# A change to a kernel

A Trainium2 kernel in Tile. Each change is traced through the code before it is run; then its result is given, and at the end why.

## The inputs

From the reference program:

~~~python
D_MODEL = 1024
BATCH = 1
SEQ = 512
DEPTH = 2
N_META = 16
MIX_WIDTH = D_MODEL
FOX_WIDTH = MIX_WIDTH // 2
RET_WIDTH = MIX_WIDTH - FOX_WIDTH
FOX_HEAD_DIM = 64
FOX_HEADS = FOX_WIDTH // FOX_HEAD_DIM
RET_HEADS = 4
RET_HEAD_DIM = RET_WIDTH // RET_HEADS
D_FF = -(-8 * D_MODEL // (3 * 256)) * 256
BLOCK_Q = 128
RET_CHUNK = 128
ROPE_BASE = 10000.0
EPS = 1e-6
FGATE_BIAS_MEAN = 3.0
RET_LOG_GAMMA = tuple(math.log(1.0 - 2.0 ** (-5 - h)) for h in range(RET_HEADS))
IN_SIZES = (FOX_WIDTH, FOX_WIDTH, FOX_WIDTH, FOX_HEADS, RET_WIDTH, RET_WIDTH, RET_WIDTH, RET_WIDTH)
IN_COLS = sum(IN_SIZES)
SPLIT_POINTS = tuple(int(v) for v in np.cumsum(IN_SIZES)[:-1])
kernel_name = "hymba_fox_retnet_hybrid"
_drawn_inputs = setup_inputs
def setup_inputs(seed: int = 0) -> dict:
    key = jax.random.key(seed)
    ks = jax.random.split(key, 12)
    f32 = jnp.float32
    x = jax.random.normal(ks[0], (BATCH, SEQ, D_MODEL), f32)
    meta_tokens = jax.random.normal(ks[1], (N_META, D_MODEL), f32)
    attn_norm = 1.0 + 0.02 * jax.random.normal(ks[2], (DEPTH, D_MODEL), f32)
    w_in = jax.random.normal(ks[3], (DEPTH, D_MODEL, IN_COLS), f32) * D_MODEL ** -0.5
    b_fgate = FGATE_BIAS_MEAN + 0.5 * jax.random.normal(ks[4], (DEPTH, FOX_HEADS), f32)
    ret_gn = 1.0 + 0.02 * jax.random.normal(ks[5], (DEPTH, RET_WIDTH), f32)
    w_out = jax.random.normal(ks[6], (DEPTH, MIX_WIDTH, D_MODEL), f32) * MIX_WIDTH ** -0.5
    ffn_norm = 1.0 + 0.02 * jax.random.normal(ks[7], (DEPTH, D_MODEL), f32)
    w_gate = jax.random.normal(ks[8], (DEPTH, D_MODEL, D_FF), f32) * D_MODEL ** -0.5
    w_up = jax.random.normal(ks[9], (DEPTH, D_MODEL, D_FF), f32) * D_MODEL ** -0.5
    w_down = jax.random.normal(ks[10], (DEPTH, D_FF, D_MODEL), f32) * D_FF ** -0.5
    final_norm = 1.0 + 0.02 * jax.random.normal(ks[11], (D_MODEL,), f32)
    return {"x": x, "meta_tokens": meta_tokens, "attn_norm": attn_norm, "w_in": w_in,
            "b_fgate": b_fgate, "ret_gn": ret_gn, "w_out": w_out, "ffn_norm": ffn_norm,
            "w_gate": w_gate, "w_up": w_up, "w_down": w_down, "final_norm": final_norm}
def setup_inputs(seed=0):
    import zlib
    import numpy as np
    out = dict(_drawn_inputs(seed))
    spreads = {}
    factors = {'ret_gn': 4.224, 'ffn_norm': 2.727, 'final_norm': 2.824}
    for name, (base, spread) in spreads.items():
        noise = np.random.default_rng([zlib.crc32(name.encode()), seed]).standard_normal(out[name].shape)
        drawn = base * np.exp(spread * noise) if base else spread * noise
        out[name] = __import__('jax').numpy.asarray(drawn.astype(out[name].dtype))
    for name, factor in factors.items():
        out[name] = (out[name] * factor).astype(out[name].dtype)
    return out
~~~

## The kernel

This version passes the check below. Parts that the changes do not touch are left out, as marked.

~~~python
import math
from contextlib import ExitStack
import numpy as np
import concourse.bass as bass
import concourse.tile as tile
from concourse import mybir
from concourse._compat import with_exitstack
F32 = mybir.dt.float32
F32R = mybir.dt.float32r
AF = mybir.ActivationFunctionType
ALU = mybir.AluOpType
D = 1024
NK = D // 128
SEQ = 512
META = 16
T = SEQ + META
DEPTH = 2
FH = 8
FP = FH // 2
RH = 4
DFF = 2816
NF = DFF // 128
ROUNDS = ((0, 3), (3, 7), (7, 11), (11, 15), (15, 19), (19, 22))
PLAIN = 2
HB = NK // 2
EPS = 1e-6
NBLK = SEQ // 128
TP = 128 * (NBLK + 1)
GAMMA = tuple(1.0 - 2.0 ** (-5 - h) for h in range(RH))
NEG = -1.0e30
HALF = T // 2
PSTEP = 416
@with_exitstack
def hybrid_kernel(ctx, tc, x_t, w_in, w_fl, w_out, w_gate, w_up, w_down, vecs, b_fg, rope, decay, mask, ident, out_t):
    nc = tc.nc
    const = ctx.enter_context(tc.tile_pool(name="const", bufs=1))
    state = ctx.enter_context(tc.tile_pool(name="state", bufs=1))
    wp = ctx.enter_context(tc.tile_pool(name="wp", bufs=2))
    tmp = ctx.enter_context(tc.tile_pool(name="tmp", bufs=2))
    psd = ctx.enter_context(tc.tile_pool(name="psd", bufs=2, space=bass.MemoryType.PSUM))
    psa = ctx.enter_context(tc.tile_pool(name="psa", bufs=4, space=bass.MemoryType.PSUM))
    h = [state.tile([128, T], F32, name=f"h{k}") for k in range(NK)]
    idt = const.tile([128, 128], F32, name="idt")
    msk = const.tile([128, T], F32, name="msk")
    pick = const.tile([32 + FH, FH], F32, name="pick")
    vec = const.tile([128, vecs.shape[1]], F32, name="vec")
    nc.scalar.dma_start(vec, vecs)
    bfg = const.tile([FH, DEPTH], F32, name="bfg")
    ones = const.tile([128, 128], F32R, name="ones")
    nc.vector.memset(ones.bitcast(F32), 1.0)
    wide = tmp.tile([128, T], F32R, name="wide", tag="sg", bufs=1)[:, 0:512]
    nc.vector.memset(wide.bitcast(F32), 1.0)
    epsc = const.tile([128, 1], F32, name="epsc")
    nc.vector.memset(epsc, EPS)
    onec = const.tile([128, 1], F32, name="onec")
    nc.vector.memset(onec, 1.0)
    nc.gpsimd.memset(msk[:, 0:T - 128], 0.0)
    p_tiles, t_tiles, pm_tiles, v_tiles, end_tiles, q_tiles, k_tiles, f_tiles = [], [], [], [], [], [], [], []
    rot = {"pm": 0}
    phase = {}
    def enter(name):
        if phase:
            phase["cm"].__exit__(None, None, None)
            phase.clear()
        if name:
            phase["cm"] = tc.tile_pool(name=name, bufs=1, reuse_waits="tile")
            phase[name] = phase["cm"].__enter__()
    def enter_att(l):
        enter("att")
        q_tiles[:] = [phase["att"].tile([128, T], F32R, name=f"qo{s}") for s in range(2)]
        k_tiles[:] = [phase["att"].tile([128, T], F32R, name=f"kc{s}") for s in range(2)]
        f_tiles[:] = [phase["att"].tile([32 + FH, T], F32R, name="fs")]
# ... lines 73 to 77 left out
        p_tiles[:] = [phase["att"].tile([128, PSTEP * NBLK + 128], F32, name="pr")]
        zero(l, ends(p_tiles[0])[96:128, :, META:2 * META])
        v_tiles[:] = [phase["att"].tile([128, TP], F32, name=f"pd{i}") for i in range(2)]
        for t in v_tiles:
            zero(l, t[:, T:TP])
        t_tiles[:] = [phase["att"].tile([128, NBLK + 1, T], F32R, name=f"pt{i}") for i in "hl"]
# ... lines 84 to 87 left out
        pm_tiles[:] = [phase["att"].tile([32, 32], F32, name=f"pm{i}") for i in range(2)] if l == 0 else []
        for t in pm_tiles:
            zero(l, t)
        end_tiles[:] = [phase["att"].tile([128, META], F32R, name=f"re{i}") for i in range(2)]
        for t in end_tiles:
            zero(l, t.bitcast(F32))
    def ends(t):
        return t.rearrange("p (n c) -> p n c", c=2 * META)[:, 4::(PSTEP + 128) // (2 * META)]
    def corners(t):
        return t.rearrange("p j c -> p (j c)").rearrange("p (n c) -> p n c", c=META)[:, ::(T + 128) // META]
    def repeat(vt, c0, n, at):
        nc.scalar.copy(vt[:, at:at + 32 * n].rearrange("p (n c) -> p n c", c=32)[:, :, 0:META],
                       vt[:, c0:c0 + META].unsqueeze(1).broadcast_to([128, n, META]))
    def zero(l, t):
        nc.gpsimd.memset(t, 0.0)
    def take(lst, key):
        t = lst[rot[key] % len(lst)]
        rot[key] += 1
        return t
    def sv(t, real, p0=0, p1=128):
        if real:
            return t[p0:p1, META:T]
        return t[p0:p1, 0:T].rearrange("p (a b) -> p a b", a=2)
    def pv(ps, real, p0=0, p1=128):
        if real:
            return ps[p0:p1, 0, 0:SEQ]
        return ps[p0:p1, :, 0:HALF]
    def pieces(real):
        if real:
            return [(META, T)]
        return [(0, HALF), (HALF, T)]
    def vcol(c):
        return vec[:, c:c + 1]
    def split(hi, lo, src, pinned=False):
        pin(nc.scalar.copy(hi, src), pinned)
        pin(nc.vector.tensor_sub(lo, src, hi.bitcast(F32)), pinned)
    jobs = []
    later = set()
    def fetch(j):
        job = jobs[j]
        if "load" in job:
            job["load"]()
        elif "raw" not in job:
            n = job["src"].shape[1]
            job["raw"] = wp.tile([128, NK, 128], F32, name="raw", tag="raw", bufs=3)
            if j > 1:
                nc.sync.dma_start(job["raw"], job["src"]) if n == NK else \
                    nc.sync.dma_start(job["raw"][:, 0:n], job["src"])
    def wring(tag):
        pool = phase["ffn"] if tag[0] == "f" else wp
        return pool.tile([128, NK, 128], F32R, name=tag, tag=tag, bufs=2 if tag[0] == "f" else 3)
    def convert(j, upto=NK, pinned=False):
        if j >= len(jobs):
            return
        job = jobs[j]
        fetch(j)
        if "make" in job:
            if "w" not in job:
                n = job["n"]
                hi, lo = (wring(job["ring"] + p) for p in ("whi", "wlo"))
# ... lines 148 to 150 left out
        n = job["src"].shape[1]
        if "w" not in job:
            job["w"] = job["own"]() if job["own"] else \
                [(NK, *[wring(i) for i in ("whi", "wlo")])]
            job["split"] = 0
        sub = nc.gpsimd.tensor_sub if job["pool"] else nc.vector.tensor_sub
        while job["split"] < min(n, upto):
            c0 = job["split"]
            c1 = min(n, c0 + (2 if j < 2 and c0 < 4 else 4))
            size, hi, lo = job["w"][c0 // job["w"][0][0]]
            o = c0 % size
# ... lines 162 to 167 left out
            job["split"] = c1
    def dense_steps(src, parts, pool=False, banks=False, ahead=(1, 4), own=None, wait=None, far=False):
        j = len(jobs)
        jobs.append({"src": src, "pool": pool, "own": own})
        def chunk(k0, k, n, xs, cols, ps, done):
            def go():
                convert(j)
                if k == 0:
                    t = [psum_a() for _ in cols] if banks else psum()
                    ps.append(t)
                    ps.append(t if banks else [t[:, b] for b in range(2)])
                size = jobs[j]["w"][0][0]
                _, hi, lo = jobs[j]["w"][(k0 + k) // size]
                wk = (k0 + k) % size
                xh, xl = xs(k)
                for i, (w, x) in enumerate(((hi, xh), (hi, xl), (lo, xh))):
                    for b, (c0, c1) in enumerate(cols):
                        nc.tensor.matmul(ps[1][b][:, 0:c1 - c0], w[:, wk, :], x[:, c0:c1],
                                         start=(k == 0 and i == 0), stop=(k == n - 1 and i == 2))
                if k == n - 1:
                    done(ps[0]) if wait is None else wait.append((ps[0], done))
                for half, at_step in enumerate(ahead):
                    if k0 + k == at_step:
                        convert(j + 1, 4 * half + 4)
                        if far:
                            convert(j + 2, 4 * half + 4)
            return go
        steps = []
        for k0, xs, n, cols, done in parts:
            ps = []
            steps += [chunk(k0, k, n, xs, cols, ps, done) for k in range(n)]
        return steps
    def run(steps):
        for f in steps:
            f()
    def late(f):
        later.add(f)
        return f
    def spread(steps, a, b):
        d = (b - a) / max(len(steps) - 1, 1)
        return [(a + (i + (0.8 if f in later else 0)) * d, f) for i, f in enumerate(steps)]
    def merge(base, *placed):
        todo = sorted((p for group in placed for p in group), key=lambda p: p[0])
        out = []
        for i, f in enumerate(base):
            while todo and todo[0][0] <= i:
                out.append(todo.pop(0)[1])
            out.append(f)
        return out + [f for _, f in todo]
    def psum():
        return psd.tile([128, 2, 512], F32, name="psd", tag="psd")
    def psum_a():
        return psa.tile([128, 512], F32, name="psa", tag="psa")
# ... lines 221 to 223 left out
    def tt(name, dt=F32):
        tag, bufs = tags[name]
        return tmp.tile([128, T], dt, name=name, tag=tag, bufs=bufs)
    def at(tag, dt=F32R, shape=(128, T), bufs=None):
        return phase["att"].tile(list(shape), dt, name=tag, tag=tag, bufs=bufs)
    def fft(tag, dt=F32R, shape=(128, T), bufs=None):
        return phase["ffn"].tile(list(shape), dt, name=tag, tag=tag, bufs=bufs)
    def col_parts(src, cols, pinned=False):
        c_all = slice(cols[0][0], cols[-1][1])
        sh = tt("sqh", F32R)
        sl = tt("sql", F32R)
        split(sh[:, c_all], sl[:, c_all], src[:, c_all], pinned)
        return sh, sl
    def first_rounding(st):
        c = slice(0, T)
        sh, sl = st["parts"] = tt("sqh", F32R), tt("sql", F32R)
        st["rounding"] = pin(nc.scalar.copy(sh[:, c], st["acc"][:, c])).ins
        pin(nc.vector.tensor_sub(sl[:, c], st["acc"][:, c], sh[:, c].bitcast(F32)))
    def col_rstd(parts, n, cols, rname, pinned=False, aside=False):
        c_all = slice(cols[0][0], cols[-1][1])
        views = [psum_a()[:, 0:c1 - c0] for c0, c1 in cols]
# ... lines 245 to 263 left out
    RSC = -1.0 / (2.0 * D)
    FULL = ((0, HALF), (HALF, T))
    REAL = ((META, T),)
    def pin(f, pinned=True):
        if pinned:
            tc.keep_in_program_order(f)
        return f
    def scale_split(st, gcol, cols, then=None):
        c = slice(cols[0][0], cols[-1][1])
        st["x"] = []
        for k in range(NK):
            xh = state.tile([128, T], F32R, name=f"xh{k}", tag=f"xh{k}")
            xl = state.tile([128, T], F32R, name=f"xl{k}", tag=f"xl{k}")
# ... lines 277 to 282 left out
            if then and k in then:
                then[k]()
    def squares(st, cols, pinned=False, att=True):
        c = slice(cols[0][0], cols[-1][1])
        acc = tt("ss")
# ... lines 288 to 302 left out
        with ExitStack() if att else tc.high_priority():
            st["parts"] = col_parts(acc, cols)
    def rstd(st, cols, rname="R", pinned=False):
        st["R"] = col_rstd(st["parts"], D, cols, rname, pinned)
    def mix_tile(i):
        return at(f"mxh{i}"), at(f"mxl{i}")
    V_ATTN, V_FFN, V_FIN, V_GN = 0, 2 * NK, 4 * NK, 5 * NK
    ROWS = ((0, 64), (64, 128))
    def load_gates(l, st):
        st["wfr"] = wp.tile([128, NK, FH], F32, name="wfr", tag="wfr", bufs=1)
        nc.sync.dma_start(st["wfr"], w_fl[l])
    def gate_weights(l, st, pinned=False):
        st["wf"] = [at(f"mx{p}2", shape=(128, HB, 128)) for p in "hl"]
        for i, wf in enumerate(st["wf"]):
            nc.gpsimd.memset(wf.bitcast(F32), 0.0)
            split(wf[:, :, 0:FH], wf[:, :, 32:32 + FH], st["wfr"][:, HB * i:HB * i + HB], pinned)
# ... lines 319 to 341 left out
    def forget_sums(l, st):
        z = st["z"]
        z2 = tt("z2")[0:FH]
        with ExitStack() if l else tc.high_priority():
            nc.vector.scalar_tensor_tensor(z, z, RSC, st["R"][0:FH, :], ALU.mult, ALU.mult)
            nc.scalar.activation(z2, z, AF.Abs, bias=bfg[:, l:l + 1])
            nc.scalar.activation(z2, z2, AF.Exp, scale=-1.0)
            nc.scalar.activation(z2, z2, AF.Ln, bias=onec[0:FH])
            nc.vector.tensor_scalar(z, z, bfg[:, l:l + 1], 0.0, ALU.add, ALU.min)
            nc.vector.tensor_tensor_scan(z2, z2, z, 0.0, ALU.add, ALU.subtract)
            nc.scalar.copy(f_tiles[0][0:FH], z2)
            nc.vector.tensor_sub(f_tiles[0][32:32 + FH], z2, f_tiles[0][0:FH].bitcast(F32))
    LOGS = "natural_log_exp_and_others"
    ROOTS = "abs_reciprocal_sqrt_and_small"
    def silu(t, then=None):
        nc.scalar.activation(t, t, AF.Silu)
        if then:
            tc.keep_in_program_order(nc.scalar.preload_act_table_set(then))
    def transpose_into(src, offs):
        out = []
        for j0 in range(0, len(offs), 4):
            grp = offs[j0:j0 + 4]
            ps = psum_a()
            for j, o in enumerate(grp):
                nc.tensor.transpose(ps[:, 128 * j:128 * j + 128], src[:, o:o + 128], idt)
            out.append((j0, len(grp), ps[:, 0:128 * len(grp)].rearrange("p (j q) -> p j q", j=len(grp))))
        return out
    def fox_dense(l, g, ly, real, st):
        QC = REAL if real else FULL
# ... lines 371 to 406 left out
        def v_done(ps):
            vt = v_tiles[0]
            for t, (c0, c1) in zip(ps, FULL):
                nc.vector.scalar_tensor_tensor(vt[:, c0:c1], t[:, 0:c1 - c0], RSC, ly["R"][:, c0:c1],
                                               ALU.mult, ALU.mult)
            repeat(vt, SEQ, 1, SEQ + 32)
            if not real:
                repeat(vt, 0, 2, SEQ + 64)
            st["vt"] = vt
        def own():
            return [(HB, *[at(f"mx{p}{i}", shape=(128, HB, 128)) for p in "hl"]) for i in range(2)]
        return [dense_steps(w_in[l, 3 * g + i], [(0, lambda k: ly["x"][k], NK, c, f)], g > 0 or (i == 2 and not first), i == 2,
                            ((), (6, 6))[i] if first and i < 2 else (1, 4), own if first and i == 2 else None, ly["wait"] if first and i < 2 else None)
                for i, (c, f) in enumerate(((QC, q_done), (FULL, k_done), (FULL, v_done)))]
    def fox_steps(g, st, ly, real):
# ... lines 422 to 424 left out
        def values():
            st["v"] = [at(f"vv{s}", shape=(128, 5, 128)) for s in range(2)]
            for j0, n, p3 in transpose_into(st["vt"], KOFF):
                for s in range(2):
                    v = st["v"][s][:, j0:j0 + n]
                    a0, a1 = ROWS[s]
                    b0, b1 = ROWS[1 - s]
                    nc.scalar.copy(v[:, :, a0:a1], p3[:, :, a0:a1])
                    nc.vector.tensor_sub(v[:, :, b0:b1], p3[:, :, a0:a1], v[:, :, a0:a1].bitcast(F32))
            st["mt"] = at("mixt", F32)
        def span(b):
            nq = META if b < 0 else 128
            nk = META if b < 0 else META + 128 * (b + 1)
            return nq, nk, (0 if b < 0 else META + 128 * b)
        def scores(s, b):
# ... lines 440 to 445 left out
            for c0, c1 in segs:
# ... lines 447 to 450 left out
                nm = tmp.tile([128, 1], F32, name="nmax", tag="nmax", bufs=6)
# ... lines 452 to 458 left out
            if b < 0:
                rsum = tmp.tile([META, 1], F32, name="rsum", tag="rsum", bufs=4)
            else:
                if (s, b) == (0, 0):
                    st["sums"] = tmp.tile([128, NBLK, 2], F32, name="sums", tag="sums")
# ... lines 464 to 477 left out
        def normalise():
            if "open" in info:
                pr, rs = info.pop("open")
                nc.vector.reciprocal(rs, rs)
                nc.vector.tensor_scalar_mul(pr, pr, rs)
# ... lines 483 to 528 left out
        steps = []
        n = len(todo)
        lag = 3
        for i in range(n + lag):
# ... lines 533 to 536 left out
            if i >= lag:
# ... lines 538 to 540 left out
                steps.append(lambda a=(s, b): turn(*a))
        steps.append(lambda: product(1))
        cut = len(steps) - lag - 1
        return steps[:cut], steps[cut:]
    KOFF = (0, 128, 256, 384, SEQ)
    KLEN = (128, 128, 128, 128, META)
    def ret_dense(l, hd, ly, real, st, which, other):
        QC = REAL if real else FULL
        def rope_done(nm, rl):
            def go(ps):
                xsw = tt("xsw")
                nc.scalar.copy(sv(xsw, rl, 0, 64), pv(ps, rl, 64, 128))
                nc.scalar.copy(sv(xsw, rl, 64, 128), pv(ps, rl, 0, 64))
                nc.vector.tensor_mul(sv(xsw, rl), sv(xsw, rl), sv(ly["sr"], rl))
                t1 = tt("tq")
                nc.vector.tensor_mul(sv(t1, rl), pv(ps, rl), sv(ly["cr"], rl))
                nc.vector.tensor_add(sv(t1, rl), sv(t1, rl), sv(xsw, rl))
                th = at(nm + "h")
                tl = at(nm + "l")
                split(sv(th, rl), sv(tl, rl), sv(t1, rl))
                st[nm] = (th, tl)
            return go
        def v_done(ps):
            vr = v_tiles[1]
            nc.vector.scalar_tensor_tensor(sv(vr, False), pv(ps, False), RSC, sv(ly["R"], False), ALU.mult, ALU.mult)
            repeat(vr, SEQ, 2, SEQ + 32)
            st["vr"] = vr
        def g_done(ps):
            sg = tt("sg")
            nc.vector.scalar_tensor_tensor(sv(sg, real), pv(ps, real), RSC, sv(ly["R"], real), ALU.mult, ALU.mult)
            st["sg"] = sg
            if hd > 1:
                with tc.issue_after(other["rounded"]) if hd == 2 else ExitStack():
                    silu(sv(sg, real), LOGS)
                return
            u, v = sv(tt("ge"), real), sv(at("gr", F32), real)
            x = sv(sg, real)
            nc.vector.tensor_scalar_max(u, x, -80.0)
            nc.scalar.activation(u, u, AF.Exp, scale=-1.0)
            nc.scalar.activation(v, u, AF.Ln, bias=onec)
            nc.scalar.activation(v, v, AF.Exp, scale=-1.0)
            st["open"] = u, v, x
        base = 3 * FP + 4 * hd
        job = {"q": (0, QC, rope_done("rq", real)), "k": (1, FULL, rope_done("rk", False)),
               "v": (2, FULL, v_done), "g": (3, QC, g_done)}
        return sum([dense_steps(w_in[l, base + job[c][0]], [(0, lambda k: ly["x"][k], NK, job[c][1], job[c][2])], True)
                    for c in which], [])
    def ret_steps(l, hd, st, real):
        QC = REAL if real else FULL
        qlo = META if real else 0
        kept = {}
        def values():
            vh = at("rvh", shape=(128, 5, 128))
            vl = at("rvl", shape=(128, 5, 128))
            mean = tmp.tile([128, 5, 1], F32, name="mean", tag="mean")
# ... lines 596 to 608 left out
        def q_start(j):
            return max(qlo, KOFF[j] if j < 4 else SEQ)
        def scores(grp):
# ... lines 612 to 621 left out
            for j in grp:
# ... lines 623 to 626 left out
                for c0, c1 in (((0, HALF), (HALF, n)) if n > 512 else ((0, n),)):
                    if ps is None or n > 512:
                        ps = psum_a()
                    off = used if len(grp) > 1 else 0
                    sc = ps[0:kn, off:off + c1 - c0]
                    ko = KOFF[j]
                    for i, (a, b) in enumerate(((kh, qh), (kh, ql), (kl, qh))):
                        nc.tensor.matmul(sc, a[:, ko:ko + kn], b[:, q0 + c0:q0 + c1], start=(i == 0), stop=(i == 2))
                    reads.append((kn, slice(used + c0, used + c1), sc, slice(d0 + c0, d0 + c1)))
                kept[j] = (used, grp[0])
                used += n
# ... lines 638 to 641 left out
            full = used if kn == 128 else used - n
            with tc.high_priority() if hd == RH - 1 and grp[0] == 2 else ExitStack():
                st["rounded"] = nc.scalar.copy(sh[:, 0:full], sd[:, 0:full]).ins
                nc.vector.tensor_sub(sl[:, 0:full], sd[:, 0:full], sh[:, 0:full].bitcast(F32))
# ... lines 646 to 653 left out
        def product(grp):
# ... lines 655 to 659 left out
            for j in grp:
                used, g0 = kept[j]
                q0 = q_start(j)
                qa = max(q0, META)
                sh, sl = kept["t", g0]
                if j == 4:
                    nc.tensor.matmul(po[:, SEQ - META:SEQ], vh[:, 4, :], kept["e"], start=False, stop=True)
                else:
                    for i, (a, b) in enumerate(((vh, sh), (vh, sl), (vl, sh))):
                        nc.tensor.matmul(po[:, qa - META:SEQ], a[:, j, :], b[:, used + qa - q0:used + T - q0],
                                         start=(j == 0 and i == 0), stop=False)
                if j == 0 and not real:
                    pm = psum_a()
                    for i, (a, b) in enumerate(((vh, sh), (vh, sl), (vl, sh))):
                        nc.tensor.matmul(pm[:, 0:META], a[:, 0, :], b[:, 0:META], start=(i == 0), stop=(i == 2))
                    nc.scalar.copy(d[:, 0:META], pm[:, 0:META])
                if j == 4:
# ... lines 677 to 687 left out
                    with tc.high_priority():
                        st["parts"] = col_parts(sq, QC)
        def weigh():
            if "open" in st:
                u, v, x = st.pop("open")
                tc.keep_in_program_order(nc.vector.scalar_tensor_tensor(u, u, 1.0, v, ALU.add, ALU.mult))
                nc.vector.scalar_tensor_tensor(v, u, 2.0, v, ALU.subtract, ALU.mult)
                nc.vector.tensor_mul(x, x, v)
            d, sg = st["d"], st["sg"]
            nc.vector.tensor_mul(sv(d, real), sv(d, real), sv(sg, real))
        def head_norm():
            d = st["d"]
            r = col_rstd(st["parts"], 128, QC, "r", aside=hd == 2 and not real)
            gn = tmp.tile([128, 1], F32, name="gn", tag="gn")
            nc.vector.tensor_scalar_mul(gn, vcol(V_GN + l * RH + hd), (1.0 if hd < 2 else -1.0) / 256.0)
            nc.vector.scalar_tensor_tensor(sv(d, real), sv(d, real), gn, sv(r, real), ALU.mult, ALU.mult)
        def gate():
            d = st["d"]
            mh, ml = mix_tile(2 * (hd % 2) + 1)
            split(sv(mh, real), sv(ml, real), sv(d, real))
            st["mix"] = (mh, ml)
        G = ((0,), (1,), (2, 3, 4))
        return [values] + [lambda g=g: scores(g) for g in G] + [lambda g=g: product(g) for g in G] + [weigh, head_norm, gate]
    def add_h(m, real):
        def go(ps):
            if isinstance(ps, list):
                for t, (c0, c1) in zip(ps, REAL if real else FULL):
                    nc.vector.tensor_add(h[m][:, c0:c1], t[:, 0:c1 - c0], h[m][:, c0:c1])
            else:
                with tc.high_priority():
                    nc.vector.tensor_add(sv(h[m], real), pv(ps, real), sv(h[m], real))
        return go
    def out_proj(l, rnd, mix, real):
        cols = REAL if real else FULL
        xs = lambda k: mix[k]["mix"]
        return sum([dense_steps(w_out[l, rnd, m2], [(4 * s, xs, 4, cols, add_h(2 * m2 + s, real)) for s in range(2)],
                                rnd == 0 or m2 < 2, rnd == 1 and m2 == 1, far=rnd == 1 and m2 == 3) for m2 in range(NK // 2)], [])
    def ffn(l, st, real, last):
        QC = REAL if real else FULL
        t0 = META if real else 0
        w = (T - t0) // 2
        HC = ((t0, t0 + w), (t0 + w, T))
        xs = lambda k: st["x"][k]
        sgs, acts = {}, {}
        held = []
        def two(t):
            return t[:, t0:T].rearrange("p (a b) -> p a b", a=2)
        def act_tile(f):
            return fft(f"ah{f % 8}"), fft(f"al{f % 8}")
        def g_done(f):
            def go(ps):
                sg = tt("sg")
                if isinstance(ps, list):
                    for v, (c0, c1) in zip(ps, QC):
                        nc.vector.scalar_tensor_tensor(sg[:, c0:c1], v[:, 0:c1 - c0], RSC, st["R"][:, c0:c1],
                                                       ALU.mult, ALU.mult)
                else:
                    nc.vector.scalar_tensor_tensor(sv(sg, real), pv(ps, real), RSC, sv(st["R"], real), ALU.mult, ALU.mult)
                silu(sv(sg, real))
                sgs[f] = sg
            return go
        def u_done(f):
            def go(ps):
                u = tt("tq")
                nc.vector.scalar_tensor_tensor(sv(u, real), pv(ps, real), RSC, sv(st["R"], real), ALU.mult, ALU.mult)
                nc.vector.tensor_mul(sv(u, real), sv(u, real), sv(sgs[f], real))
                fh, fl = act_tile(f)
                split(sv(fh, real), sv(fl, real), sv(u, real))
                acts[f] = (fh, fl)
            return go
        def x_forms(k):
            def go():
                if k == 0:
                    st["t"] = [[fft(f"t{p}{i}", shape=(128, 2, 4, w)) for p in "hl"] for i in range(2)]
                s = fft("S", F32, (128, 6, w), 2)
                a, b = ((h[k][:, c0:c1], h[HB + k][:, c0:c1]) for c0, c1 in HC)
                g0, g1 = vcol(V_FFN + l * NK + k), vcol(V_FFN + l * NK + HB + k)
                with tc.issue_after(st["scaled"].ins) if real else ExitStack():
                    nc.scalar.activation(s[:, 0:2], two(h[k]), AF.Copy, scale=g0)
                nc.vector.tensor_sub(s[:, 2], s[:, 1], s[:, 0])
                for i in range(2):
                    nc.vector.scalar_tensor_tensor(s[:, 3 + i], b[1], g1, s[:, 1 + i], ALU.mult, ALU.subtract)
                nc.vector.scalar_tensor_tensor(s[:, 5], a[1], g1, s[:, 4], ALU.mult, ALU.subtract)
                th, tl = (t[:, k % 2] for t in st["t"][k // 2])
                split(th, tl, s[:, 2:6])
            return go
        def t_form(i):
            return lambda k: [t[:, k % 2, i] for t in st["t"][k // 2]]
        def x_block(row, col):
            c0, c1 = HC[col]
            return lambda k: [t[:, c0:c1] for t in st["x"][HB * row + k]]
        def add_job(**job):
            job["ring"] = "f" if len(jobs) % 2 else ""
            jobs.append(job)
            return len(jobs) - 1
        def need(j):
            for i in range(j, min(j + 3, len(jobs))):
                if i <= j or "make" in jobs[i]:
                    convert(i)
        def splits(hi, lo, src):
            nc.scalar.copy(hi, src)
            nc.vector.tensor_sub(lo, src, hi.bitcast(F32))
        def product(j, o, x, bank, fresh, final, n=HB, done=None):
            def chunk(k):
                def go():
                    if k == 0:
                        need(j)
                    _, hi, lo = jobs[j]["w"][0]
                    xh, xl = x(k)
                    for i, (a, b) in enumerate(((hi, xh), (hi, xl), (lo, xh))):
                        nc.tensor.matmul(bank()[:, 0:b.shape[-1]], a[:, o + k, :], b, start=(fresh and k == 0 and i == 0),
                                         stop=(k == n - 1 and i == 2), skip_group_check=not (fresh and final))
                    if k == n - 1 and done:
                        done()
                return go
            return [chunk(k) for k in range(n)]
        class Unit:
            def __init__(self, f):
                self.f = f
                self.t = {}
                self.w1 = add_job(load=self.load, make=self.make1, n=NK)
            def rest(self):
                self.w2 = add_job(load=self.load, make=self.make2, n=NK)
                self.w3 = add_job(load=self.load, make=self.make3, n=NK)
            def last(self):
                self.w4 = add_job(load=self.load, make=self.make4, n=HB)
            def load(self):
                if "a" not in self.t:
                    for n, src, pool, tag, bufs in (("a", w_gate, wp, "raw", 3), ("b", w_up, phase["ffn"], "fraw", 2)):
                        self.t[n] = pool.tile([128, NK, 128], F32, name=tag, tag=tag, bufs=bufs)
                        nc.sync.dma_start(self.t[n], src[l, self.f])
            def make1(self, hi, lo):
                splits(hi, lo, self.t["a"])
            def make2(self, hi, lo):
                a, b = self.t["a"], self.t["b"]
                s = self.t["s"] = fft("S", F32, (128, NK, 128), 2)
                nc.vector.tensor_add(s[:, HB:NK], b[:, 0:HB], b[:, HB:NK])
                nc.vector.tensor_sub(s[:, 0:HB], s[:, HB:NK], a[:, 0:HB])
                splits(hi, lo, s)
            def make3(self, hi, lo):
                a, b = self.t["a"], self.t["b"]
                nc.vector.tensor_sub(b[:, 0:HB], a[:, 0:HB], b[:, 0:HB])
                splits(hi, lo, b)
            def make4(self, hi, lo):
                a, s = self.t["a"], self.t["s"]
                nc.vector.tensor_sub(a[:, HB:NK], a[:, HB:NK], s[:, 0:HB])
                splits(hi, lo, a[:, HB:NK])
            def bank(self, n):
                def go():
                    if n not in self.t:
                        if n == "x":
                            self.t["x"] = psum_a()
                        else:
                            ps = self.t["zy"] = psum()
                            self.t["z"], self.t["y"] = ps[:, 0], ps[:, 1]
                    return self.t[n]
                return go
            def keep(self, i):
                def go():
                    if i == 0:
                        self.t["e"] = fft("e", F32, (128, 3, w), 2)
                    with tc.high_priority():
                        nc.scalar.copy(self.t["e"][:, i], self.t["x"][:, 0:w])
                        if i == 2:
                            e3 = self.t["e"][:, 2]
                            nc.vector.tensor_add(e3, self.t["y"][:, 0:w], e3)
                return go
            def done(self):
# ... lines 856 to 860 left out
                nc.vector.scalar_tensor_tensor(sg[:, c], sg[:, c], RSC, st["R"][:, c], ALU.mult, ALU.mult)
                silu(sg[:, c], None if self.f < NF - 1 else ROOTS if last else LOGS)
                u = tt("tq")
                nc.vector.scalar_tensor_tensor(u[:, c], sg[:, c], RSC, st["R"][:, c], ALU.mult, ALU.mult)
# ... lines 865 to 869 left out
                acts[self.f] = (fh, fl)
            def head(self):
                x, y, z = (self.bank(n) for n in "xyz")
                return (product(self.w1, 0, x_block(0, 0), x, True, False, done=self.keep(0))
                        + product(self.w1, HB, x_block(1, 0), z, True, True))
            def middle(self):
                x, y = (self.bank(n) for n in "xy")
                return (product(self.w2, 0, t_form(2), x, False, False, done=self.keep(1))
                        + product(self.w2, HB, t_form(0), y, True, False)
                        + product(self.w3, 0, t_form(1), x, False, False, done=self.keep(2)))
            def tail(self):
                x, y = (self.bank(n) for n in "xy")
                return (product(self.w3, HB, t_form(3), x, False, True)
                        + product(self.w4, 0, x_block(1, 1), y, False, True, done=self.done))
        def down_job(p, f0, f1):
            n = f1 - f0
            t = {}
            def load():
                if t:
                    return
                t["r"] = wp.tile([128, NK, 128], F32, name="raw", tag="raw", bufs=3)
                for s in range(2):
                    nc.sync.dma_start(t["r"][:, s * n:s * n + n], w_down[l, 2 * p + s, :, f0:f1])
            return add_job(load=load, make=lambda hi, lo: splits(hi, lo, t["r"][:, 0:2 * n]), n=2 * n)
        def down(j, s, m, f0, f1, banks):
            n = f1 - f0
            ps = []
            def chunk(k):
                def go():
                    if k == 0:
                        need(j)
                        ps.append([psum_a() for _ in HC] if banks else psum())
                    t = ps[0] if banks else [ps[0][:, b] for b in range(2)]
                    cols = QC if real and not banks else HC
                    _, hi, lo = jobs[j]["w"][0]
                    fh, fl = acts[f0 + k]
                    for i, (a, b) in enumerate(((hi, fh), (hi, fl), (lo, fh))):
                        for v, (c0, c1) in zip(t, cols):
                            nc.tensor.matmul(v[:, 0:c1 - c0], a[:, s * n + k, :], b[:, c0:c1],
                                             start=(k == 0 and i == 0), stop=(k == n - 1 and i == 2))
                    if k == n - 1:
                        if banks:
                            for v, (c0, c1) in zip(t, HC):
                                nc.vector.tensor_add(h[m][:, c0:c1], v[:, 0:c1 - c0], h[m][:, c0:c1])
                        else:
                            nc.vector.tensor_add(sv(h[m], real), pv(ps[0], real), sv(h[m], real))
                return go
            return [chunk(k) for k in range(n)]
        steps = []
        tails = []
        fills = []
        for r, (f0, f1) in enumerate(ROUNDS):
            for f in range(f0, f1):
                if f < PLAIN:
                    steps += dense_steps(w_gate[l, f], [(0, xs, NK, QC, g_done(f) if f else held.append)], banks=f == 1, far=f == 0)
                    steps += dense_steps(w_up[l, f], [(0, xs, NK, QC, u_done(f))])
                    continue
                u = Unit(f)
                steps += u.head()
                for v in tails:
                    v.last()
                    steps += v.tail()
                tails = []
                u.rest()
                steps += u.middle()
                if fills:
                    p, g0, g1 = fills.pop(0)
                    j = down_job(p, g0, g1)
                    steps += down(j, 0, 2 * p, g0, g1, not real)
                    u.last()
                    steps += u.tail()
                    steps += down(j, 1, 2 * p + 1, g0, g1, False)
                else:
                    tails = [u]
            for p, g0, g1 in fills:
                j = down_job(p, g0, g1)
                for s in range(2):
                    steps += down(j, s, 2 * p + s, g0, g1, False)
            fills = [(p, f0, f1) for p in range(NK // 2)]
        n = f1 - f0
        js = [down_job(p, f0, f1) for p, _, _ in fills]
        if not last:
            for p in range(NK // 2):
                for s in range(2):
                    steps += down(js[p], s, 2 * p + s, f0, f1, False)
        else:
            PA, PB = (t0, t0 + 272), (t0 + 272, T)
            ca, cb = slice(*PA), slice(*PB)
            na, nb = PA[1] - PA[0], PB[1] - PB[0]
            fin = {}
            def add_part(m, c0, c1, bank):
                def go():
                    f = nc.vector.tensor_add(h[m][:, c0:c1], bank()[:, 0:c1 - c0], h[m][:, c0:c1])
                    if c0 > t0:
                        pin(f)
                return go
            rnd = []
            for c0, c1 in (PA, PB):
                for m in range(NK):
                    ps = []
                    def bank(ps=ps):
                        if not ps:
                            ps.append(psum_a())
                        return ps[0]
                    rnd += product(js[m // 2], m % 2 * n, lambda k, c0=c0, c1=c1: [t[:, c0:c1] for t in acts[f0 + k]],
                                   bank, True, True, n, add_part(m, c0, c1, bank))
            def scale_a(m):
                nc.scalar.activation(fin["ya"][m // HB][:, m % HB], h[m][:, ca], AF.Copy, scale=gf[:, m:m + 1])
            def scale_b(*ms):
                for m in ms:
                    pin(nc.scalar.activation(fin["yb"][:, m], h[m][:, cb], AF.Copy, scale=gf[:, m:m + 1]))
            def square_b(m):
                if m == 0:
                    t = fft("S", F32, (128, 6, w), 2)
                    fin["one"] = [t[:, i, 0:nb] for i in range(3)]
                    fin["acc"], fin["rb"], fin["tb"] = (t[:, i, 0:nb] for i in range(3, 6))
                    d = fin["acc"]
                elif m < NK - 3:
                    fin["sq", m] = d = tt("sq")[:, 0:nb]
                else:
                    d = fin["one"][m - NK + 3]
                pin(nc.scalar.activation(d, h[m][:, cb], AF.Square))
            def sum_b(m):
                pin(nc.vector.tensor_add(fin["acc"], fin["acc"], fin["sq", m]))
            def out(y, r, k, c0, c1):
                pair = r.unsqueeze(1).broadcast_to([128, 2, c1 - c0])
                pin(nc.vector.tensor_mul(y, y, pair))
                nc.sync.dma_start(out_t[k:k + 2, :, c0 - META:c1 - META].rearrange("k p c -> p k c"), y)
            def out_a(k):
                out(fin["ya"][k // HB][:, k % HB:k % HB + 2], fin["ra"], k, *PA)
            def out_b(k):
                out(fin["yb"][:, k:k + 2], fin["rb"], k, *PB)
            def root(r, v):
                pin(nc.scalar.activation(r, v, AF.Abs_reciprocal_sqrt, bias=epsc, scale=1.0 / D))
            def newton(i, r, v, a):
                if i == 0:
                    pin(nc.vector.tensor_mul(a, r, r))
                elif i == 1:
                    pin(nc.vector.scalar_tensor_tensor(a, v, D * EPS, a, ALU.add, ALU.mult))
                else:
                    pin(nc.vector.scalar_tensor_tensor(r, a, 3.0 * D, r, ALU.subtract, ALU.mult))
            def sums(v, parts):
                for i, t in enumerate(parts):
                    nc.tensor.matmul(v, ones if t.dtype == F32R else ones.bitcast(F32), t, start=(i == 0), stop=(i == len(parts) - 1))
# ... lines 1014 to 1026 left out
            def after_0():
                hi, lo, acc = fin["a"]
                pin(nc.vector.tensor_sub(lo, acc, hi.bitcast(F32)))
                square_b(0)
            def after_1():
                square_b(1)
            def after_2():
                fin["va"] = psum_a()[:, 0:na]
                sums(fin["va"], fin["a"][0:2])
                fin["ra"], fin["ta"] = (fft("e", F32, (128, T), 2)[:, 0:na] for _ in range(2))
                root(fin["ra"], fin["va"])
                sum_b(1)
                square_b(2)
            def after_3():
                for i in range(3):
                    newton(i, fin["ra"], fin["va"], fin["ta"])
                sum_b(2)
                square_b(3)
                out_a(0)
                scale_b(0)
            def after_4():
                sum_b(3)
                square_b(4)
                scale_b(1)
            def after_5():
                square_b(5)
                scale_b(2)
            def after_6():
                sum_b(4)
                square_b(6)
# ... lines 1057 to 1071 left out
            places = [(end, after_a)] + [(end + n * (i + 1), f) for i, f in enumerate(
                (after_0, after_1, after_2, after_3, after_4, after_5, after_6, after_7))]
            steps += merge(rnd, places)
        for i in range(HB):
            steps.insert(NK + 4 + 7 * i, x_forms(i))
        steps.insert(NK + 4, lambda: g_done(0)(held[0]))
        steps.insert(NK + 4, lambda: rstd(st, QC))
        steps.insert(4, lambda: squares(st, QC, False, False))
        return steps
    gf = const.tile([128, NK], F32, name="gf")
    nc.vector.tensor_scalar_mul(gf, vec[:, V_FIN:V_FIN + NK], RSC)
    def layer(l):
        real = l == DEPTH - 1
        QC = REAL if real else FULL
# ... lines 1086 to 1088 left out
        def ropes():
            for i, n in enumerate(("cr", "sr")):
                t = at(n, F32)
                nc.sync.dma_start(t, rope[i])
                nc.vector.scalar_tensor_tensor(t, t, RSC, ly["R"], ALU.mult, ALU.mult)
                ly[n] = t
        def fd(g):
            return fox_dense(l, g, ly, real, fox[g])
        def rd(hd, which):
            return ret_dense(l, hd, ly, real, ret[hd], which, ret[RH - 1])
# ... lines 1099 to 1102 left out
        def start():
            if l == 0:
                idle = psum_a()
                for _ in range(9):
                    nc.tensor.matmul(idle, ones, wide, start=True, stop=True)
                def piece(queue, c0, c1):
                    for j in range(2):
                        fetch(j)
                        queue.dma_start(jobs[j]["raw"][:, c0:c1], jobs[j]["src"][:, c0:c1])
# ... lines 1112 to 1119 left out
                def parts(k):
                    for j in range(2):
                        convert(j, upto[k], True)
                scale_split(ly, V_ATTN, FULL, {k: lambda k=k: parts(k) for k in upto})
                gate_weights(0, ly, True)
            else:
                scale_split(ly, V_ATTN + l * NK, FULL)
        def start_ffn():
            scale_split(ff, V_FFN + l * NK, QC)
        q, k, v = fd(0)
        qk = [f for pair in zip(q, k) for f in pair]
        stats = [lambda: rstd(ly, FULL, pinned=l == 0)]
        gates = [lambda: forget_gates(l, ly)]
        def first_parts():
            first_rounding(ly)
            convert(3, NK, True)
        def aside():
            for i, (ps, done) in enumerate(ly["wait"]):
                t = tt("tq")
                pin(nc.scalar.copy(sv(t, False), pv(ps, False)))
                ly["wait"][i] = t, done
            convert(4, NK, True)
        def scaled():
            t, done = ly["wait"].pop(0)
            done(t)
        sums = [lambda: forget_sums(l, ly)]
# ... lines 1146 to 1151 left out
        def ret_places(hd, *places):
            f = rs[hd]
            return list(zip(places, (f[0], f[1], f[2], f[4], f[3], f[5], f[6], f[7], f[8], f[9])))
# ... lines 1155 to 1192 left out
def kernel(x, meta_tokens, attn_norm, w_in, b_fgate, ret_gn, w_out, ffn_norm, w_gate, w_up, w_down, final_norm):
# ... lines 1194 to 1208 left out
    def tiles(w):
        n = w.shape[2] // 128
        return w.reshape(DEPTH, w.shape[1] // 128, 128, n, 128).transpose(0, 3, 2, 1, 4)
    def col(v):
        return v.reshape(-1, 128).T
# ... lines 1214 to 1221 left out
        "w_gate": tiles(a["w_gate"]),
        "w_up": tiles(a["w_up"]),
# ... lines 1224 to 1233 left out
    for n, v in ins.items():
        v = np.ascontiguousarray(v)
        arrays[n] = v
        args.append(nc.dram_tensor(n, v.shape, mybir.dt.from_np(v.dtype), kind="ExternalInput").ap())
    args.append(nc.dram_tensor("out_t", (NK, 128, SEQ), F32, kind="ExternalOutput").ap())
# ... lines 1239 to 1244 left out
~~~

## The check

Each version is built for the chip and then run in the instruction-level simulator with its race detector on. The run must end, and the outputs must be finite and agree with the reference within bounds. A version can fail by a data race, a semaphore race, a deadlock, NaN or inf, wrong values, a read of memory that it has not written, or a refusal by the build. The simulator fills memory that was never written with NaN and refuses most reads of bytes that still belong to an earlier tile. Tile gives a tile its slot at its first write; tiles of one tag take their slots in the order in which the code first writes them, while other ready work may be reordered; a deadlock over slots is found when the kernel is built.

## Change 1, to the kernel above

~~~diff
--- before.py
+++ after.py
@@ -20,7 +20,7 @@
 RH = 4
 DFF = 2816
 NF = DFF // 128
-ROUNDS = ((0, 3), (3, 7), (7, 11), (11, 15), (15, 19), (19, 22))
+ROUNDS = ((0, 2), (2, 6), (6, 10), (10, 14), (14, 18), (18, 22))
 PLAIN = 2
 HB = NK // 2
 EPS = 1e-6
@@ -721,7 +721,7 @@
         cols = REAL if real else FULL
         xs = lambda k: mix[k]["mix"]
         return sum([dense_steps(w_out[l, rnd, m2], [(4 * s, xs, 4, cols, add_h(2 * m2 + s, real)) for s in range(2)],
-                                rnd == 0 or m2 < 2, rnd == 1 and m2 == 1, far=rnd == 1 and m2 == 3) for m2 in range(NK // 2)], [])
+                                rnd == 0 or m2 < 3, rnd == 1 and m2 == 1, far=rnd == 1 and m2 > 1) for m2 in range(NK // 2)], [])
     def ffn(l, st, real, last):
         QC = REAL if real else FULL
         t0 = META if real else 0
@@ -916,35 +916,27 @@
                 return go
             return [chunk(k) for k in range(n)]
         steps = []
-        tails = []
         fills = []
+        units = {}
         for r, (f0, f1) in enumerate(ROUNDS):
             for f in range(f0, f1):
                 if f < PLAIN:
-                    steps += dense_steps(w_gate[l, f], [(0, xs, NK, QC, g_done(f) if f else held.append)], banks=f == 1, far=f == 0)
-                    steps += dense_steps(w_up[l, f], [(0, xs, NK, QC, u_done(f))])
+                    steps += dense_steps(w_gate[l, f], [(0, xs, NK, QC, g_done(f) if f else held.append)], banks=f == 1, far=True)
+                    steps += dense_steps(w_up[l, f], [(0, xs, NK, QC, u_done(f))], far=f == 0)
                     continue
-                u = Unit(f)
-                steps += u.head()
-                for v in tails:
-                    v.last()
-                    steps += v.tail()
-                tails = []
+                for i in (f, f + 1) if f == PLAIN else (f,):
+                    if i not in units:
+                        units[i] = Unit(i)
+                        steps += units[i].head()
+                u = units[f]
                 u.rest()
                 steps += u.middle()
-                if fills:
-                    p, g0, g1 = fills.pop(0)
-                    j = down_job(p, g0, g1)
-                    steps += down(j, 0, 2 * p, g0, g1, not real)
-                    u.last()
-                    steps += u.tail()
-                    steps += down(j, 1, 2 * p + 1, g0, g1, False)
-                else:
-                    tails = [u]
-            for p, g0, g1 in fills:
+                p, g0, g1 = fills.pop(0)
                 j = down_job(p, g0, g1)
-                for s in range(2):
-                    steps += down(j, s, 2 * p + s, g0, g1, False)
+                steps += down(j, 0, 2 * p, g0, g1, not real or f < PLAIN + 2)
+                u.last()
+                steps += u.tail()
+                steps += down(j, 1, 2 * p + 1, g0, g1, False)
             fills = [(p, f0, f1) for p in range(NK // 2)]
         n = f1 - f0
         js = [down_job(p, f0, f1) for p, _, _ in fills]
~~~

### Trace

1. The diff, in order.
   - `ROUNDS` becomes 2,4,4,4,4,4. This changes when the act tiles `ah{f % 8}` are read, the `down_job` sizes and the final `n` (3 to 4).
   - `out_proj`: job m2 = 2 of round 1 gets `pool` True (GpSimd subtract) and `far` True. Its `banks` argument is unchanged.
   - `far` is now True for both plain gate jobs and for up job 0. This touches rings `whi`/`wlo` (3 slots), `raw` (3) and the ffn rings (2).
   - The heads of units 2 and 3 run together, which touches `psa`, `psd` and `e`.
   - `tails` is gone. Every unit pops one fill. `down(j, 0, ...)` takes `psa` banks when `f < PLAIN + 2`, in the last layer too.

2. Does every unit find a fill? Round 0 has f = 0, 1, both below PLAIN, so both `continue`; then `fills` gets four entries (p,0,2). Round 1 (f = 2..5) pops exactly four, and each later round of four pops four. The last assignment, (p,18,22), feeds `js`. There is no empty pop and no unconsumed round, and 22 = NF is covered.

3. Are act tiles overwritten too soon? Slot 0 is f = 0, then 8, 16. acts 0 and 1 are read by the downs at f = 2..5, and f = 8 is written in round 2 (6..9). In a middle trip, f = 10..13 uses slots 2..5, last held by 2..5 and read in round 2, before f = 10. In the last, 18..21 takes slots 2..5, held by 10..13 and read in 14..17. Rounds of four fit eight slots.

4. Down sizes. For (0,2), n = 2: the DMAs fill `t["r"][:, 0:2]` and `[:, 2:4]`, `splits` takes `0:4`, and matmul index `s * n + k` reaches 3. For n = 4 the index reaches 7, within NK = 8. The slice handed to `make` is in left-out lines of `convert`.

5. Does PSUM run out with two heads open? `psd` has two slots of two banks. Gate 0 is released by `g_done(0)`, inserted before up 0 ends; up 0 and up 1 are released by `u_done`. Head 2 writes z2 and head 3 writes z3, so both `psd` slots are held. If the next down called `psum()`, PE would block on zy2, whose release needs a later tail. The new line is `down(j, 0, 2 * p, g0, g1, not real or f < PLAIN + 2)`, so f = 2 uses `psum_a()` twice. `psa` then holds x2, x3 and two down banks: exactly four. Gate 1's two `psa` banks were released by `g_done(1)` before that.
   Unit 2's tail needs no new bank. `done` ends zy2, so `down(j, 1, ..., False)` gets that slot while zy3 stays. At f = 3, `psa` holds x3 and two more; after its tail, `psd` is free for the second half. From f = 4 in the last layer, zy4 and one down tile make two. No cycle.

6. Are the open accumulations safe while others start? x2 and x3 continue with start False after `keep(0)`, but each is a separate tile in its own bank, and z and y lie in different banks. The Trainium skill says a `first_mm` clears bits only in its own bank and quadrants, so head 3's start cannot clear x2. `keep(0)` reads x between matmuls; that page allows a synchronised read of a partial sum, and Tile orders it.

7. Weight rings. Call w2(2) job a. The order is w1(2) = a-2, w1(3) = a-1, a, w3 = a+1, down = a+2, w4 = a+3, w2(3) = a+4, w3(3) = a+5, down = a+6, w4(3) = a+7, w1(4) = a+8, then a period of five. Rings alternate by parity and the worse one has two slots.
   - Head 3 runs `need(a-1)` up to a+1: that ring holds a-1 and a+1.
   - The first down runs `need(a+2)` up to a+4: a has been used up, leaving a+2 and a+4.
   - The tail uses a+1 (w3) first. Only w4's product calls `need(a+3)`, which makes a+5 in the slot of a+1, whose reads are already emitted.
   - `down(j, 1)` reads a+2, with only a+4 beside it.
   - Then unit 3 calls `need(a+4)`, making a+6 after a+2's last read. For f = 4, w1 sits where w2(3) sat in this argument and the pattern repeats.
   - At the end, js0..js3 are all read twice (PA, then PB): two per ring fit. js2 is made at `need(js0)`, after the last `down(j, 1)`.

8. Far conversion of plain jobs. With gate 0 = g, g converts g+1 and g+2; up 0 converts g+2 and g+3; gate 1 converts g+3 and w1(2). Each has three live `whi` slots at most, and the job before is already used up. m2 = 2 of round 1 likewise holds itself, m2 = 3 and gate 0. Allocation follows job order because j+1 is converted before j+2. Is `phase["ffn"]` open when w1(2) may take its `f` ring? Gate 1's step 1 is original index 17, and `x_forms(0)`, using `fft`, is placed at original 12, so the phase is already open.

9. Raw data. a2 and a3 are live together, with r0 as the third `raw` slot. `need(a+2)` loads r0 and then `make4(2)` frees a2. r1 comes at a+6. a4 comes at a+8, after `make4(3)` at a+7. b2 and b3 fill `fraw`; b4 comes after `make3(2)`. s2 ends at a+3 before s3 starts at a+4, so tag `S` fits two. `e` holds e2 and e3; e4 follows `done` of unit 2. Any extra prefetch in `convert` is unseen.

10. Does the earlier down corrupt inputs? The first `h` add now happens in unit 2's block. The x_forms land at original indices 12, 18, 24, 30, all before head 2 at 32, so every `h[k]` read for the forms precedes the adds in code, and Tile keeps that order. The products read `st["x"]` and `st["t"]`, not `h`. All four forms exist before unit 2's middle.

11. Operand legality and the last layer. With banks True, `cols = HC` = (16,272),(272,528): 256 columns per bank, and the add uses the same HC. The GpSimd subtract on m2 = 2 has its operands in SBUF: raw and ring tiles. The Trainium skill says GpSimd cannot reach PSUM; none is involved.

12. The final part: `product(js[m // 2], m % 2 * n, ..., n)` with n = 4 spans 0..7, and the placement `end + n * (i + 1)` scales with n. `end`, and the tiles chosen for `ya` and `yb`, are in left-out lines (`after_a` and nearby), so nothing is concluded from them.

13. Weighing: no fault emerges. The riskiest new access is the pair of open heads filling both `psd` slots; `f < PLAIN + 2` closes it by sending the intervening down to the two remaining `psa` banks. The rings and act slots close by count. The forecast is a pass, with the unseen final block as the residual doubt.

Verdict before the run: it passes the check (chance of passing: 79 in 100).

### Result

The version passed the check.

## Why change 1 passed

A near version deadlocked:

~~~text
DeadlockException: Deadlock detected!
Tile fwhi_12117 (needed by I-12120, InstTensorCopy from kernel.py::788) is waiting for a slot of tag 'fwhi' (without tag= or offset=, a tile's tag is its name) of pool 'ffn' (bufs=2); all of that tag's slots are held by fwhi_12006, fwhi_12071.
Tile psd_12097 (needed by I-12098, InstMatmult from kernel.py::908) is waiting for a slot of tag 'psd' (without tag= or offset=, a tile's tag is its name) of pool 'psd' (bufs=2); all of that tag's slots are held by psd_11993, psd_12026.
[cut]
~~~

From that version to this one:

~~~diff
--- before.py
+++ after.py
@@ -934,5 +934,5 @@
                 p, g0, g1 = fills.pop(0)
                 j = down_job(p, g0, g1)
-                steps += down(j, 0, 2 * p, g0, g1, not real)
+                steps += down(j, 0, 2 * p, g0, g1, not real or f < PLAIN + 2)
                 u.last()
                 steps += u.tail()
~~~

The easiest place to break is the last layer's PSUM while units 2 and 3 are both open. Each head's second product writes `bank("z")`, which takes a `psum()` tile, and `psd` has `bufs=2`. Both slots are therefore held until each unit's `done`, which its own `tail()` reaches.

The first `down(j, 0, ...)` stands between unit 2's `middle()` and `tail()`. With `not real` alone it would take `psum()` in the last layer. The near version did so: `psd_12097`, needed by a matmul, waits on `psd_11993` and `psd_12026`, likely the two units' z/y tiles. Unit 2's tail comes behind that matmul in TensorE's order, so the slot is not freed. The `fwhi_12117` wait is likely a consequence: a prefetched weight split whose ring slots await the matmuls stuck behind.

`f < PLAIN + 2` sends the down at f = 2 and 3 to `psum_a()`. At f = 2, `psa` then holds x2, x3 and two down banks, exactly its `bufs=4`. After unit 2's `done`, `down(j, 1, ..., False)` gets the freed `psd` slot. From f = 4 one unit is open, so its tile and one down tile fit.

In the original kernel both units were open too, but `v.tail()` came before any down. The deciding rule, slots against holders, comes from the code and the message.

On a chip. No chip run of this version is shown, and a pass in the simulator leaves that open.

The trace in hindsight. The forecast was right, and step 5 decided it by finding the full `psd` ring and the four `psa` banks.

Step 5's "Gate 1's two `psa` banks" is false for the last layer, where the new clause acts: `QC` is `REAL`, one range, so `[psum_a() for _ in cols]` takes one bank. Step 9's "`need(a+2)` loads r0" is false: `need(j)` converts j to j + 2, so `need(a)` already loads r0, and `need(a+1)` then makes w4(2). The order r0 before `make4(2)` stands, and so does the slot count.

Steps 4, 9 and 12 left doubts over `convert`, its prefetch, and the unseen final block; the pass settles these for the simulator only.

To carry over. When a change opens two accumulation units before either one's tail, count the PSUM tiles of each pool held at every step issued in between, separately for each layer variant, and check that each new tile has a slot whose release is not queued behind it.
